# A change to a kernel

A Trainium2 kernel in Tile. Each change is traced through the code before it is run; then its result is given, and at the end why.

## The inputs

From the reference program:

~~~python
D_MODEL = 1024
BATCH = 1
SEQ = 256
DEPTH = 2
D_MIX = D_MODEL
D_RG = D_MIX // 2
RG_BLOCKS = 8
RG_BLOCK_W = D_RG // RG_BLOCKS
CONV_W = 4
RG_C = 8.0
GLA_HEADS = 4
GLA_VD = D_MIX - D_RG
GLA_KD = GLA_VD // 2
GLA_DK = GLA_KD // GLA_HEADS
GLA_DV = GLA_VD // GLA_HEADS
GLA_RANK = 16
GLA_TAU = 16.0
GLA_CHUNK = 64
D_IN = 2 * D_RG + 2 * GLA_KD + 2 * GLA_VD + GLA_RANK
D_FF = 2816
N_EXPERTS = 8
TOP_K = 2
N_DENSE = (DEPTH + 1) // 2
N_MOE = DEPTH // 2
EPS = 1e-6
DEPTH_2 = 1
GRID_W = 64
CTX_LEN = 256
HEAD_DIM = 64
A_HEADS = 4
R_HEADS = 4
R_DK = 64
R_DV = 128
A_QK = A_HEADS * 2 * HEAD_DIM
A_V = A_HEADS * 2 * HEAD_DIM
R_QK = R_HEADS * R_DK
R_V = R_HEADS * R_DV
D_IN_2 = 2 * A_QK + A_V + 2 * R_QK + 2 * R_V
D_MIX_2 = A_V + R_V
Q_BLOCK = 128
RET_CHUNK = 128
ROPE_BASE = 10000.0
N_EXPERTS_2 = 64
N_GROUPS = 8
TOPK_GROUPS = 4
TOP_K_2 = 8
D_EXPERT = D_MODEL // 4
D_SHARED = D_MODEL // 4
ROUTED_SCALE = 2.5
MOE_BLOCK = 128
NORM_EPS = 1e-6
_drawn_inputs = setup_inputs
def setup_inputs(seed=0):
    out = dict(first_inputs(seed))
    for name, value in second_inputs(seed + 1).items():
        if name != "x":
            out[name + "_2"] = value
    return out
def setup_inputs(seed=0):
    import zlib
    import numpy as np
    out = dict(_drawn_inputs(seed))
    spreads = {}
    factors = {'rg_ba': 31.975,
     'rg_bx': 6.36,
     'lambda_q2_2': 3.128,
     'lambda_k2_2': 8.0,
     'dattn_norm_g_2': 3.303,
     'ret_norm_g_2': 3.69}
    for name, (base, spread) in spreads.items():
        noise = np.random.default_rng([zlib.crc32(name.encode()), seed]).standard_normal(out[name].shape)
        drawn = base * np.exp(spread * noise) if base else spread * noise
        out[name] = __import__('jax').numpy.asarray(drawn.astype(out[name].dtype))
    for name, factor in factors.items():
        out[name] = (out[name] * factor).astype(out[name].dtype)
    return out
~~~

## The kernel

This version passes the check below. Parts that the changes do not touch are left out, as marked.

~~~python
import numpy as np
from contextlib import ExitStack
import concourse.bass as bass
import concourse.tile as tile
from concourse import mybir
F32 = mybir.dt.float32
F32R = mybir.dt.float32r
I32 = mybir.dt.int32
U32 = mybir.dt.uint32
AF = mybir.ActivationFunctionType
OP = mybir.AluOpType
AX = mybir.AxisListType
PSUM = bass.MemoryType.PSUM
# ... lines 14 to 45 left out
def _ccols():
    o = 0
    for name, n in (("id", 128), ("tri", 128), ("ones", 128), ("iota", 128), ("causal", 64), ("lt8", 64),
# ... lines 49 to 53 left out
def _consts():
# ... lines 55 to 60 left out
    put("ones", np.ones((128, 128)))
    put("tri", (p[:, None] < p[None, :]).astype(np.float32))
    put("iota", np.broadcast_to(p[None], (128, 128)))
    put("causal", ((p[:, None] % 64) <= p[None, :64]).astype(np.float32))
    lt = (np.arange(8)[None, :] < np.arange(8)[:, None]).astype(np.float32)
    put("lt8", np.broadcast_to(lt.reshape(1, 64), (128, 64)))
# ... lines 67 to 73 left out
    put("cap", np.broadcast_to(cap[None], (128, 64)))
    return c
def _consts2():
    p = np.arange(128, dtype=np.float32)
    rel = p[None, :] - p[:, None]
    one = np.ones((128, 1), np.float32)
# ... lines 80 to 82 left out
def _rope():
    f32 = np.float32
    t = np.arange(256)
    rows = (t // 64).astype(f32)
    cols = (t % 64).astype(f32)
    inv = np.power(f32(10000.0), -np.arange(16, dtype=f32) / f32(16)).astype(f32)
    ang = np.stack([rows[:, None] * inv, cols[:, None] * inv], 1).astype(f32)
# ... lines 90 to 109 left out
def layout(I):
    I = {k: np.asarray(v) for k, v in I.items()}
# ... lines 112 to 152 left out
    A["fg"] = np.stack([np.broadcast_to(I["final_g"], (128, 1024)),
                        np.broadcast_to(I["final_norm_g_2"], (128, 1024))])
# ... lines 155 to 175 left out
    put("ret", np.concatenate([np.broadcast_to(v[None], (64, 4)) for v in (rf, rb)]))
    put("dg", I["dattn_norm_g_2"].reshape(128, 1))
    put("rg", I["ret_norm_g_2"].reshape(128, 1))
    put("rbias", np.broadcast_to(I["router_bias_2"].reshape(1, 64), (128, 64)))
    put("retb", np.broadcast_to(np.concatenate([rf, rb])[None], (128, 8)))
    A["lq"] = np.broadcast_to(np.concatenate([I[n + "_2"].reshape(64) for n in
# ... lines 182 to 195 left out
        self.k, self.order, self.at = k, [], 0
# ... lines 197 to 259 left out
class K:
    def __init__(self, ctx, tc, I, out, dbg=None, stop=None):
        self.ctx, self.tc, self.nc, self.I, self.out = ctx, tc, tc.nc, I, out
        self.dbg, self.stop = dbg or {}, stop
        nc = tc.nc
        self.V, self.S, self.G, self.T = nc.vector, nc.scalar, nc.gpsimd, nc.tensor
# ... lines 266 to 281 left out
    def split(self, w, eng=None):
        hi = self.sb.tile([128, 1024], F32R, name="whi", tag="whi", bufs=NSPLIT)
        lo = self.sb.tile([128, 1024], F32R, name="wlo", tag="wlo", bufs=NSPLIT)
        self.S.copy(hi, w)
# ... lines 286 to 289 left out
    def mm3(self, out, x, w, start, stop):
        mm = self.T.matmul
        mm(out, x[0], w[0], start=start, stop=False, skip_group_check=True)
        mm(out, x[0], w[1], start=False, stop=False, skip_group_check=True)
        mm(out, x[1], w[0], start=False, stop=stop, skip_group_check=True)
    def fill(self, n=1, other=1):
        while self.fillers and (n > 0 and self.ring.can_get() if self.fillers[0][0] else other > 0):
            weights, f = self.fillers.pop(0)
            f()
            n -= weights
            other -= not weights
    def setup(self, pp):
        nc, sb, V, S = self.nc, self.sb, self.V, self.S
        I = self.I
        self.par = sb.tile([128, NPAR], F32, name="par")
        nc.scalar.dma_start(self.par, I["par"])
        lq = pp.tile([128, 4, 64], F32, name="lq")
        nc.scalar.dma_start(lq, I["lq"].rearrange("p (a b) -> p a b", a=4))
        self.x = sb.tile([128, 2, 1024], F32, name="x")
        nc.scalar.dma_start(self.x, I["x"].rearrange("(t p) d -> p t d", p=128))
        self.cst = sb.tile([128, NCST], F32, name="cst")
        nc.scalar.dma_start(self.cst, I["cst"])
        self.mhalf = sb.tile([128, 8], F32, name="mhalf")
        V.memset(self.mhalf, -0.5)
        self.cT = []
        for k, src in enumerate((("c",), ("c2", "cc"))):
            t = sb.tile([128, 8, 32], F32, name="cT%d" % k)
            a = sb.tile([128, 8 * len(src)], F32, name="cs%d" % k)
            for j, n in enumerate(src):
                S.activation(out=a[:, 8 * j:8 * j + 8], in_=self.p(n), func=AF.Silu)
                w = 32 // len(src)
                V.tensor_copy(t[:, :, j * w:(j + 1) * w],
                              a[:, 8 * j:8 * j + 8].unsqueeze(2).broadcast_to([128, 8, w]))
            self.cT.append(t)
        self.ident = self.c("id")
        self.ones = self.c("ones")
        n = 20
        lo = PAR["lam"][0]
        v = self.par[:, lo:lo + n]
        t = [pp.tile([128, n], F32, name="sp%d" % i) for i in range(7)]
        nv, al, e, s, s2, a, m = t
        V.tensor_scalar(out=nv, in0=v, scalar1=-1.0, scalar2=None, op0=OP.mult)
        V.tensor_tensor(out=al, in0=v, in1=nv, op=OP.max)
        S.activation(out=e, in_=al, func=AF.Exp, scale=-1.0)
        V.tensor_scalar(out=a, in0=e, scalar1=2.0, scalar2=None, op0=OP.add)
        V.reciprocal(out=s, in_=a)
        V.tensor_tensor(out=s, in0=s, in1=e, op=OP.mult)
        V.tensor_tensor(out=s2, in0=s, in1=s, op=OP.mult)
        V.tensor_scalar(out=a, in0=s2, scalar1=1.0 / 17, scalar2=1.0 / 15, op0=OP.mult, op1=OP.add)
        for k in (13, 11, 9, 7, 5, 3, 1):
            V.tensor_tensor(out=a, in0=a, in1=s2, op=OP.mult)
            V.tensor_scalar(out=a, in0=a, scalar1=1.0 / k, scalar2=None, op0=OP.add)
        V.tensor_tensor(out=a, in0=a, in1=s, op=OP.mult)
        V.tensor_scalar(out=m, in0=nv, scalar1=0.0, scalar2=None, op0=OP.max)
        self.sp = sb.tile([128, n], F32, name="sp")
        V.scalar_tensor_tensor(out=self.sp, in0=a, scalar=2.0, in1=m, op0=OP.mult, op1=OP.add)
        self.sp2 = sb.tile([128, 8], F32, name="sp2")
        V.tensor_scalar(out=self.sp2, in0=self.sp[:, :8], scalar1=2.0, scalar2=None, op0=OP.mult)
        self.nsp4 = sb.tile([128, 8], F32, name="nsp4")
        V.tensor_scalar(out=self.nsp4, in0=self.sp[:, :8], scalar1=-4.0, scalar2=None, op0=OP.mult)
        self.lg = sb.tile([128, 12], F32, name="lg")
        V.tensor_scalar(out=self.lg, in0=self.sp[:, 8:20], scalar1=-1.0, scalar2=None, op0=OP.mult)
        self.rbh = sb.tile([128, 16], F32, name="rbh")
        lo = PAR["rb0"][0]
        V.tensor_scalar(out=self.rbh, in0=self.par[:, lo:lo + 16], scalar1=0.5, scalar2=None, op0=OP.mult)
        self.gnh = sb.tile([128, 4], F32, name="gnh")
        lo = PAR["gn0"][0]
        V.tensor_scalar(out=self.gnh[:, 0:2], in0=self.par[:, lo:lo + 2], scalar1=0.5, scalar2=None, op0=OP.mult)
        V.tensor_scalar(out=self.gnh[:, 2:3], in0=self.p("dg"), scalar1=0.8, scalar2=None, op0=OP.mult)
        V.tensor_scalar(out=self.gnh[:, 3:4], in0=self.p("rg"), scalar1=0.5, scalar2=None, op0=OP.mult)
        pr = pp.tile([128, 2, 64], F32, name="lpr")
        V.tensor_tensor(out=pr, in0=lq[:, 0:2], in1=lq[:, 2:4], op=OP.mult)
        l2 = pp.tile([128, 2], F32, name="l2")
        V.reduce_sum(out=l2, in_=pr, axis=AX.X)
        S.activation(out=l2, in_=l2, func=AF.Exp)
        self.nlam = sb.tile([128, 1], F32, name="nlam")
        V.tensor_tensor(out=self.nlam, in0=l2[:, 1:2], in1=l2[:, 0:1], op=OP.subtract)
        lam_init = 0.8 - 0.6 * float(np.exp(-0.3 * 0))
        V.tensor_scalar(out=self.nlam, in0=self.nlam, scalar1=-lam_init, scalar2=None, op0=OP.add)
    def ada_piece(self, st, b, i, al):
        T, sb, l = self.T, self.sb, st["l"]
        k0, n = ADA[b]
        if b == 0 and i == 0:
            st["bada"] = sb.tile([12, 512], F32, name="bada", tag="bada", bufs=1)
            self.nc.scalar.dma_start(st["bada"], self.I["bada"][l])
            st["mod"] = sb.tile([128, 32], F32, name="mod%d" % l, tag="mod", bufs=2)
        if i == 0:
# ... lines 377 to 392 stand in the diff
        pt = al([128, 4, 128])
        for j in range(4):
            T.transpose(pt[:, j, :], rows[:, 128 * j:128 * j + 128], self.ident)
        v = pt.rearrange("p j (g r) -> p g j r", r=32)
        m = st["mod"][:, 8 * b:8 * b + 16]
        nm = ((("mix0", "mix1", "g1"), ("ffn0", "ffn1", "g2"))[b // 2])[l]
        V.tensor_copy(m.rearrange("p (g j) -> p g j", g=4), v[:, :, :, 0])
        mods = [("12"[b // 2], m)]
        if b == 0 and l == 2:
            mc = sb.tile([128, 16], F32, name="modc")
            V.tensor_copy(mc.rearrange("p (g j) -> p g j", g=4), v[:, :, :, 16])
            mods.append(("c", mc))
        for k, m in mods:
            A = st["A" + k] = sb.tile([128, 8], F32, name="A" + k, tag="A" + k, bufs=1 if k == "c" else 2)
            V.scalar_tensor_tensor(out=A, in0=m[:, 8:16], scalar=1.0, in1=self.p(nm), op0=OP.add, op1=OP.mult)
            st["B" + k] = m[:, 0:8]
    def ada_gate(self, st, b, al, j):
        nm = "gm" if b == 1 else "gf"
# ... lines 411 to 417 stand in the diff
            return pool.tile(shape, F32, name="ada", tag=tag, bufs=bufs)
        def al2(shape):
            ps, tag, bufs = self.spare
            return ps.tile(shape, F32, name="ada", tag=tag, bufs=bufs)
        jobs, rest = [], []
        for st, b in todo:
            for i in range(2 * ADA[b][1]):
                jobs.append((True, lambda st=st, b=b, i=i: self.ada_piece(st, b, i, al)))
                if rest and i % 2 == 0:
                    jobs.append(rest.pop(0))
            while rest:
                jobs.append(rest.pop(0))
            if b % 2 == 0:
                rest = [(False, lambda st=st, b=b: self.ada_cols(st, b, al2))]
            else:
                rest = [(False, lambda st=st, b=b, j=j: self.ada_gate(st, b, al2, j)) for j in range(2)]
        return jobs + rest
    def rms(self, v, n):
        r = self.sb.tile([128, 8], F32, name="rstd", tag="rstd", bufs=2)
        self.G.tensor_tensor(out=r[:, :n], in0=v, in1=self.mhalf[:, :n], op=OP.pow)
        return r
    def msq(self):
        return self.sb.tile([128, 8], F32, name="msq", tag="msq", bufs=4)
    def norm(self, x, xn, ss=None, junk=None, raws=0):
        V, S = self.V, self.S
        v = self.msq()
        if ss is None:
            ss = self.msq()
            sq = [xn[:, 0], xn[:, 1]] if junk is None else junk
            S.activation(out=sq[0], in_=x[:, 0], func=AF.Square, scale=1.0 / 32, accum_out=ss[:, 0:1])
            V.scalar_tensor_tensor(out=sq[1], in0=x[:, 1], scalar=1.0 / 1024, in1=x[:, 1], op0=OP.mult, op1=OP.mult, accum_out=ss[:, 1:2])
            V.tensor_scalar(out=v[:, 0:2], in0=ss[:, 0:2], scalar1=EPS, scalar2=None, op0=OP.add)
        else:
            V.scalar_tensor_tensor(out=v[:, 0:2], in0=ss[:, 0:4:2], scalar=EPS, in1=ss[:, 1:4:2], op0=OP.add, op1=OP.add)
        r = self.rms(v[:, 0:2], 2)
        self.ring.early(1, raws, self.G)
        self.scaled(x, xn, r)
    def scaled(self, x, xn, r):
        V, S = self.V, self.S
        S.activation(out=xn[:, 0, 0:512], in_=x[:, 0, 0:512], func=AF.Copy, scale=r[:, 0:1])
        V.tensor_scalar(out=xn[:, 1], in0=x[:, 1], scalar1=r[:, 1:2], scalar2=None, op0=OP.mult)
        S.activation(out=xn[:, 0, 512:1024], in_=x[:, 0, 512:1024], func=AF.Copy, scale=r[:, 0:1])
    def act_tiles(self):
        hi = self.sb.tile([128, 8, 256], F32R, name="acth", tag="acth", bufs=2)
        lo = self.sb.tile([128, 8, 256], F32R, name="actl", tag="actl", bufs=2)
        return hi, lo
    def put(self, ps, A, B, hi, lo, on_act):
        V, S = self.V, self.S
        n = ps.shape[-1]
        t = self.sb.tile([128, 2, 256], F32, name="putt", tag="putt", bufs=3)[:, 0, :n]
        if on_act:
            S.activation(out=t, in_=ps, func=AF.Identity, bias=B, scale=A)
            S.copy(hi, t)
        else:
            S.activation(out=hi, in_=ps, func=AF.Identity, bias=B, scale=A)
            V.tensor_scalar(out=t, in0=ps, scalar1=A, scalar2=B, op0=OP.mult, op1=OP.add)
        return lambda: V.tensor_tensor(out=lo, in0=t, in1=hi.bitcast(F32), op=OP.subtract)
    def flip_xn(self, xn, ps, tags, dp):
        tag, bufs = tags[dp]
        b = ps.tile([128, 2, 256], F32, name="tps", tag=tag, bufs=bufs)
        for t in range(2):
            for k in range(2):
                d = 2 * dp + k
                self.T.transpose(b[:, k, 128 * t:128 * t + 128], xn[:, t, 128 * d:128 * d + 128], self.ident)
        return b
    def to_T(self, xn, A, B, ps, tags, banks=None):
        hi, lo = self.act_tiles()
        V, S = self.V, self.S
        if banks is None:
            banks = [self.flip_xn(xn, ps, tags, dp) for dp in range(4)]
        tt = {}
        def scaled(dp):
            b = banks[dp]
            t = tt[dp] = self.sb.tile([128, 2, 256], F32, name="putt", tag="putt", bufs=3)
            for k in range(2):
                d = 2 * dp + k
                if dp % 2 == 0:
                    S.activation(out=t[:, k], in_=b[:, k], func=AF.Identity, bias=B[:, d:d + 1], scale=A[:, d:d + 1])
                else:
                    V.tensor_scalar(out=t[:, k], in0=b[:, k], scalar1=A[:, d:d + 1], scalar2=B[:, d:d + 1], op0=OP.mult, op1=OP.add)
        def parts(dp):
            c = slice(2 * dp, 2 * dp + 2)
            S.copy(hi[:, c], tt[dp])
# ... lines 501 to 512 left out
    def proj_T(self, h, ps, w2s=None, after=()):
        for g in range(2):
            wh, wl = w2s[g] if w2s is not None else self.granule()
            for ct in range(2):
                for k in range(4):
# ... lines 518 to 521 left out
                    for i, (a, b) in enumerate(((wh, 0), (wh, 1), (wl, 0))):
                        mm(out, a[:, o:o + 128], h[b][:, d, :], start=(g == 0 and ct == 0 and k == 0 and i == 0),
                           stop=(g == 1 and k == 3 and i == 2), skip_group_check=True)
# ... lines 525 to 535 left out
    def proj_tok256(self, h, ps, w2s, after=()):
        for g in range(2):
            wh, wl = w2s[g]
            for k in range(4):
                d = 4 * g + k
                for t in range(2):
# ... lines 542 to 544 left out
                    for i, (a, b) in enumerate(((0, wh), (0, wl), (1, wh))):
                        mm(ps[:, t, :], x[a], b[:, o:o + 256], start=(d == 0 and t == 0 and i == 0),
                           stop=(d == 7 and i == 2), skip_group_check=True)
# ... lines 548 to 583 left out
    def mixer(self, l, st, h, jobs):
        nc, V, S, T, sb, I = self.nc, self.V, self.S, self.T, self.sb, self.I
        flat = "p a b -> p (a b)"
        with self.pool("mx") as mp, self.pool("mxp", PSUM) as ps:
# ... lines 588 to 601 left out
            for j in range(2):
                b = bank([128, 2, 256], "y")
                self.proj_T(h, b)
                S.copy(up[:, 2 * j:2 * j + 2, 3:259], b)
# ... lines 606 to 608 left out
            S.copy(fh, wfl)
            V.tensor_tensor(out=fl, in0=wfl, in1=fh.bitcast(F32), op=OP.subtract)
            b = bank([128, 512], "t")
            for d in range(8):
                for i, (a, k) in enumerate(((fh, 0), (fh, 1), (fl, 0))):
                    T.matmul(b[:16, :256], a[:, 16 * d:16 * d + 16], h[k][:, d, :], start=(d == 0 and i == 0),
                             stop=(d == 7 and i == 2), skip_group_check=True)
            fT = mp.tile([16, 256], F32, name="fT")
            S.copy(fT, b[:16, :256])
# ... lines 618 to 664 left out
            S.copy(k, bk)
# ... lines 666 to 671 left out
            V.tensor_tensor(out=d1, in0=cs, in1=cs[:, :, 31:32].broadcast_to([128, 8, 64]), op=OP.subtract)
# ... lines 673 to 680 left out
            V.tensor_tensor(out=d2, in0=cs, in1=cs[:, :, 63:64].broadcast_to([128, 8, 64]), op=OP.subtract)
# ... lines 682 to 695 left out
            for t in range(2):
                S.copy(v[:, t], pv[t])
            self.fill(2)
            sps = [bank([128, 2, 2, 64], "y") for _ in range(2)]
            for n in range(4):
                r, t = (n % 2) * 64, n // 2
                for hd in range(4):
                    hb = (hd % 2) * 64
                    T.matmul(sps[hd % 2][r:r + 64, t, hd // 2, :], kl[hb:hb + 64, 4 * (hd // 2) + n, :],
                             q[hb:hb + 64, hd // 2, 64 * n:64 * n + 64], start=True, stop=True, skip_group_check=True)
            kps = bank([128, 2, 256], "t")
            for t in range(2):
                for ct in range(2):
                    T.transpose(kps[:, t, 128 * ct:128 * ct + 128], k[:, ct, 128 * t:128 * t + 128], self.ident)
# ... lines 710 to 719 left out
            for par in range(2):
                for r in (0, 64):
                    V.copy_predicated(out=sT[r:r + 64, :, par, r:r + 64],
                                      mask=mask[r:r + 64].unsqueeze(1).broadcast_to([64, 4, 64]),
                                      data=sps[par][r:r + 64].rearrange("p a b c -> p (a b) c"))
            ket = mp.tile([128, 2, 256], F32, name="ket", tag="zA")
            S.copy(ket, kps)
# ... lines 727 to 742 left out
            for n in range(3):
                r, t = (n % 2) * 64, n // 2
                for hd in range(4):
                    hb = (hd % 2) * 64
                    T.matmul(ups[n % 2][hb:hb + 64, n // 2, hd // 2, :], ket[r:r + 64, t, 64 * hd:64 * hd + 64],
                             v[r:r + 64, t, 128 * hd:128 * hd + 128], start=True, stop=True, skip_group_check=True)
# ... lines 749 to 752 left out
            S.copy(stt[:, 0], ups[0][:, 0])
# ... lines 754 to 760 left out
            for j in range(2):
                c = slice(2 * j, 2 * j + 2)
                V.tensor_tensor(out=hs[:, c], in0=hs[:, c], in1=gl[:, c], op=OP.mult)
                S.copy(cat[0][:, c], hs[:, c])
# ... lines 765 to 774 left out
            for t in range(2):
                for hd in range(4):
                    T.matmul(po[t][:, 128 * hd:128 * hd + 128], sT[:, 2 * t + hd // 2, hd % 2, :], v[:, t, 128 * hd:128 * hd + 128],
                             start=True, stop=False, skip_group_check=True)
                    for n in (2 * t, 2 * t + 1):
                        if n:
                            r = (n % 2) * 64
                            T.matmul(po[t][r:r + 64, 128 * hd:128 * hd + 128], qin[:, hd // 2, hd % 2, 64 * n:64 * n + 64],
                                     stt[:, n - 1, hd // 2, :], start=False, stop=n % 2 == 1, skip_group_check=True)
# ... lines 784 to 802 left out
    def head_norm(self, sq, po, sg, mult=True):
# ... lines 804 to 812 left out
        for t in range(2):
            src = sg[:, t] if mult else po[t]
            V.tensor_tensor(out=sg[:, t].rearrange("p (a b) -> p a b", a=4), in0=src.rearrange("p (a b) -> p a b", a=4),
                            in1=r[:, 4 * t:4 * t + 4].unsqueeze(2).broadcast_to([128, 4, 128]), op=OP.mult)
    def heads_T(self, ps, src, gain, cat, tags):
        V, S, T = self.V, self.S, self.T
        for j in range(2):
            b = ps.tile([128, 2, 256], F32, name="hT", tag=tags[j][0], bufs=tags[j][1])
            for i in range(2):
                for t in range(2):
                    c = 2 * j + i
                    T.transpose(b[:, i, 128 * t:128 * t + 128], src[:, t, 128 * c:128 * c + 128], self.ident)
# ... lines 825 to 829 left out
    def ffn(self, h, nu, ps, finish, pool, nfill, tbufs, mid={}):
        V, S, T = self.V, self.S, self.T
        y = [[ps.tile([128, 512], F32, name="fy", tag="y", bufs=4) for _ in range(2)] for _ in range(2)]
        pend = None
        def second(u, G):
            b = ps.tile([128, 2, 2, 128], F32, name="gT", tag="t", bufs=tbufs)
            for f in range(2):
                for t in range(2):
                    T.transpose(b[:, f, t], G[t][:, 128 * f:128 * f + 128], self.ident)
# ... lines 839 to 841 left out
            S.copy(gh, bf)
# ... lines 843 to 891 left out
    def gather_jobs(self, mp, ps, blocks, moe):
        V, S, T = self.V, self.S, self.T
# ... lines 894 to 908 left out
        def turned():
# ... lines 910 to 912 left out
            for j in range(nb):
                for t in range(2):
                    T.transpose(b[:, j, t], Pf[:, t, 128 * j:128 * j + 128], self.ident)
            PT = mp.tile([128, 2, 2, 128], F32R, name="PT", tag="PT", bufs=3)
            S.copy(PT[:, :nb], b[:, :nb])
            gp = ps.tile([128, 2], F32, name="gp", tag="t", bufs=2)
            for j, blk in enumerate(blocks):
                o = 0
                for col, n in blk:
                    for t in range(2):
                        T.matmul(gp[o:o + n, j:j + 1], Pf[:, t, 128 * j + o:128 * j + o + n], gate[:, t, col:col + 1],
                                 start=t == 0, stop=t == 1, skip_group_check=True)
                    o += n
            gs = mp.tile([128, 2], F32, name="gs", tag="gs", bufs=2)
            S.copy(gs[:, :nb], gp[:, :nb])
# ... lines 928 to 942 left out
        def part(d):
# ... lines 944 to 946 left out
            for t in range(2):
                for xx in (xnh, xnl):
                    T.matmul(b, xx[:, t, 128 * d:128 * d + 128], R["P"][:, t, :n], start=i == 0, stop=i == 3,
                             skip_group_check=True)
# ... lines 951 to 964 left out
    def experts(self, groups, nu, moe, gp, mp, ps, R, extra, tail, lead=()):
        V, S, T = self.V, self.S, self.T
# ... lines 967 to 974 left out
        def second(st):
            G, u, y = st["G"], st["u"], st["y"]
            def flip():
                b = ps.tile([128, 2, 128], F32, name="gT", tag="t", bufs=2)
                for f in range(2):
                    T.transpose(b[:, f], G[:, 128 * f:128 * f + 128], self.ident)
                if st["light"]:
                    st["g"] = mp.tile([128, 2, 128], F32, name="ghf", tag="gh", bufs=2)
                    S.copy(st["g"], b)
                else:
                    gh = mp.tile([128, 2, 128], F32R, name="gh", tag="gh", bufs=2)
                    gl = mp.tile([128, 2, 128], F32R, name="glo", tag="glo", bufs=2)
                    S.copy(gh, b)
                    V.tensor_tensor(out=gl, in0=b, in1=gh.bitcast(F32), op=OP.subtract)
                    st["g"] = (gh, gl)
            def go():
                if st["light"]:
                    w2 = [self.ring.get(), self.ring.get()]
                    g = st["g"]
                    for f in range(2):
                        for cc in range(2):
                            for e in range(2):
                                mm(y[cc][64 * e:64 * e + 64, :], g[:, f, 64 * e:64 * e + 64],
                                   w2[e][:, 1024 * f + 512 * cc:1024 * f + 512 * cc + 512], start=f == 0, stop=f == 1,
                                   skip_group_check=True)
# ... lines 1000 to 1008 left out
        def scatter(st, last=False):
# ... lines 1010 to 1013 left out
            for cc in range(2):
# ... lines 1015 to 1017 left out
                S.copy(yh[:, c], yg[cc])
# ... lines 1019 to 1021 left out
            def job(cc, t):
                c = slice(512 * cc, 512 * cc + 512)
                b = ps.tile([128, 512], F32, name="sc", tag="ty"[t] if last else "t", bufs=(2, 4)[t] if last else 2)
                mm(b, PT[:, j, t], yh[:, c], start=True, stop=False, skip_group_check=True)
                mm(b, PT[:, j, t], yl[:, c], start=False, stop=True, skip_group_check=True)
# ... lines 1027 to 1029 left out
        for gi, blocks in enumerate(groups):
# ... lines 1031 to 1039 left out
            for j, blk in enumerate(blocks):
# ... lines 1041 to 1043 left out
                for u in range(nu):
# ... lines 1045 to 1049 left out
                    for half in range(2):
                        if light:
                            w = [self.ring.get(), self.ring.get()]
                        for k in range(4):
                            d = 4 * half + k
                            if light:
                                for e in range(2):
                                    mm(hb[64 * e:64 * e + 64, :], x[:, d, 64 * e:64 * e + 64],
                                       w[e][:, 512 * k:512 * k + 512], start=d == 0, stop=d == 7, skip_group_check=True)
# ... lines 1059 to 1101 left out
    def dense_fallback(self, n, src, gtab, moe, ps):
        tc, nc, V, S, T = self.tc, self.nc, self.V, self.S, self.T
        xnh, xnl, A, B, gf = [moe[k] for k in ("xnh", "xnl", "A", "B", "gf")]
        mm = T.matmul
        with self.pool("fb") as fp:
            h = self.sb.tile([128, 8, 256], F32, name="hfb", tag="actl", bufs=2)
            for dp in range(4):
                b = ps.tile([128, 2, 256], F32, name="fbt", tag="t", bufs=2)
                for k in range(2):
                    d = 2 * dp + k
                    for t in range(2):
                        o = b[:, k, 128 * t:128 * t + 128]
                        mm(o, xnh[:, t, 128 * d:128 * d + 128].bitcast(F32), self.ident, start=True, stop=False, skip_group_check=True)
                        mm(o, xnl[:, t, 128 * d:128 * d + 128].bitcast(F32), self.ident, start=False, stop=True, skip_group_check=True)
# ... lines 1116 to 1122 left out
            with tc.For_i(0, n) as i:
# ... lines 1124 to 1139 left out
                for t in range(2):
                    b = ps.tile([128, 2, 128], F32, name="fbg", tag="t", bufs=2)
                    for f in range(2):
                        T.transpose(b[:, f], G[:, t, 128 * f:128 * f + 128], self.ident)
                    S.copy(gT, b)
# ... lines 1145 to 1149 left out
    def xn_parts(self, xn, xnh, xnl, t, eng=None):
        self.S.copy(xnh[:, t], xn[:, t])
# ... lines 1152 to 1155 left out
    def router_parts(self, rp, n):
        S, V, w = self.S, self.V, self.rw
        wh = rp.tile([128, 8 * n], F32R, name="rwh")
        wl = rp.tile([128, 8 * n], F32R, name="rwl")
        S.copy(wh, w)
        V.tensor_tensor(out=wl, in0=w, in1=wh.bitcast(F32), op=OP.subtract)
        return wh, wl
    def router(self, rp, ps, wh, wl, n, h):
        S, V, T = self.S, self.V, self.T
        b = ps.tile([128, 512], F32, name="lgT", tag="t", bufs=2)
        for d in range(8):
            for i, (a, k) in enumerate(((wh, 0), (wh, 1), (wl, 0))):
                T.matmul(b[:n, :256], a[:, n * d:n * d + n], h[k][:, d, :], start=(d == 0 and i == 0), stop=(d == 7 and i == 2),
                         skip_group_check=True)
        lT = rp.tile([n, 256], F32, name="lT")
        S.copy(lT, b[:n, :256])
        b2 = ps.tile([128, 2, n], F32, name="lgp", tag="t", bufs=2)
        for t in range(2):
            T.transpose(b2[:, t], lT[:, 128 * t:128 * t + 128], self.ident[:n, :n])
        return b2
    def rank8(self, rp, v):
        V = self.V
        s = [128, 2, 8, 8]
        o, e = v.unsqueeze(2).broadcast_to(s), v.unsqueeze(3).broadcast_to(s)
# ... lines 1180 to 1190 left out
    def moe1(self, st, st2, ss, hcf):
        nc, tc, V, S, T, I = self.nc, self.tc, self.V, self.S, self.T, self.I
        A, B = st["A2"], st["B2"]
        with self.pool("me") as mp, self.pool("mep", PSUM) as ps, self.pool("eg") as gp:
# ... lines 1195 to 1203 left out
            with self.pool("rt") as rp:
# ... lines 1205 to 1211 left out
                S.copy(lg, lgp)
# ... lines 1213 to 1224 left out
                tri, ones = self.c("tri"), self.ones
                T.matmul(b[:, 0], tri, sel[:, 0], start=True, stop=True, skip_group_check=True)
                T.matmul(b[:, 1], ones, sel[:, 0], start=True, stop=False, skip_group_check=True)
                T.matmul(b[:, 1], tri, sel[:, 1], start=False, stop=True, skip_group_check=True)
# ... lines 1229 to 1237 left out
                on = rp.tile([128, 1], F32, name="on")
# ... lines 1239 to 1243 left out
                V.tensor_tensor(out=gate, in0=gate, in1=s.unsqueeze(2).broadcast_to([128, 2, 8]), op=OP.mult)
                for i, f in enumerate(jobs):
                    f()
                    if i == 2:
                        fb = ps.tile([128, 512], F32, name="flp", tag="t", bufs=2)
                        T.matmul(fb[0:1, 0:1], on, ones[:, 0:1], start=True, stop=True)
# ... lines 1250 to 1262 left out
            with tc.If(fl > 0):
                with self.pool("fg") as fp:
                    gtab = fp.tile([128, 2, N1 * NU], F32, name="gtab")
                    V.tensor_tensor(out=ov, in0=ov, in1=gate, op=OP.mult)
                    for t in range(2):
                        V.tensor_copy(gtab[:, t].rearrange("p (a b) -> p a b", b=NU),
                                      ov[:, t].unsqueeze(2).broadcast_to([128, N1, NU]))
                    self.dense_fallback(N1 * NU, I["wm"], gtab, moe, ps)
            with self.pool("ex") as ep:
# ... lines 1272 to 1274 left out
                def parts(k):
# ... lines 1276 to 1278 left out
                    S.copy(out["hc"][0][:, c], hcf[:, c])
# ... lines 1280 to 1290 left out
    def mixer2(self, st, jobs, hc, sx, su):
        nc, V, S, T, sb, I = self.nc, self.V, self.S, self.T, self.sb, self.I
        mm = T.matmul
        with self.pool("m2") as mp, self.pool("m2p", PSUM) as ps:
# ... lines 1295 to 1315 left out
            for j in range(2):
                b = bank([128, 2, 256], "h")
                self.proj_T(hc, b, wk[j], [lambda: self.fill(1)] * 2)
                S.copy(dkT[:, 2 * j:2 * j + 2, 0:256], b)
# ... lines 1320 to 1350 left out
            def flip(ro, dst, scale=1.0):
                b = bank([128, 2, 256], "t")
                for ct in range(2):
                    for t in range(2):
                        T.transpose(b[:, ct, 128 * t:128 * t + 128], ro[:, t, 128 * ct:128 * ct + 128], self.ident)
                S.activation(out=dst, in_=b, func=AF.Copy, scale=scale)
            def value(vt, i, j, hh, w2s, f1, f2):
                b = proj(hh, w2s, f1, f2)
                S.copy(vt[:, i, :, 256 * j:256 * j + 256], b)
# ... lines 1360 to 1379 left out
            for k in range(2):
                V.tensor_tensor(out=ex[:, 4 * k:4 * k + 4], in0=ex[:, 4 * k:4 * k + 4],
                                in1=c2[:, 2 + k:3 + k].broadcast_to([128, 4, 128]), op=OP.mult)
# ... lines 1383 to 1404 left out
            def att_b(u):
                p = st8[u]
                b = bank([128, 4, 128], "t")
                for k in range(4):
                    T.transpose(b[:, k], p[:, 0, 128 * k:128 * k + 128], self.ident)
                aT = st8[u] = mp.tile([128, 4, 128], F32, name="aT", tag="aT")
                S.copy(aT, b)
            def att_c(u):
                hd, t = units[u]
                for k in range(4):
                    mm(oa[t][:, 128 * hd:128 * hd + 128], st8[u][:, k], dv[:, k // 2, k % 2, 128 * hd:128 * hd + 128],
                       start=k == 0, stop=k == 3, skip_group_check=True)
# ... lines 1417 to 1434 left out
            def kv(srcs, tiles):
                k = mp.tile([128, 2, 256], F32, name="kdec", tag="kdec")
                for i, t in enumerate(tiles):
                    V.tensor_tensor(out=k[:, i].rearrange("p (a b) -> p a b", a=4), in0=srcs[:, t].rearrange("p (a b) -> p a b", a=4),
                                    in1=kd[:, 4 * i:4 * i + 4].unsqueeze(2).broadcast_to([128, 4, 64]), op=OP.mult)
                return k
            def kvm(k, i0, tiles):
                b = bank([128, 4, 128], "t")
                for i, t in enumerate(tiles):
                    for hd in range(4):
                        mm(b[64 * i:64 * i + 64, hd], k[:, i, 64 * hd:64 * hd + 64], rv[:, i0, t, 128 * hd:128 * hd + 128],
                           start=True, stop=True, skip_group_check=True)
# ... lines 1447 to 1458 left out
            S.copy(scx, kvm(ka, 0, (0, 1)))
# ... lines 1460 to 1467 left out
            def state_b():
# ... lines 1469 to 1471 left out
                S.copy(S0[0:64], scx[0:64])
                S.copy(S1[64:128], scx[64:128])
                for hd in range(4):
                    V.tensor_scalar(out=ga[:, hd], in0=scx[:, hd], scalar1=gc[:, hd:hd + 1], scalar2=None, op0=OP.mult)
            def keys_T():
                for j in range(2):
                    b = bank([128, 2, 256], "t")
                    for i in range(2):
                        for t in range(2):
                            T.transpose(b[:64, i, 128 * t:128 * t + 128], ro4[:, t, 64 * (2 * j + i):64 * (2 * j + i) + 64], self.ident)
                    S.copy(rkT[:, 2 * j:2 * j + 2], b[:64])
# ... lines 1483 to 1493 left out
            def queries_T(j):
                for hd in (2 * j, 2 * j + 1):
                    b = bank([128, 256], "t")
                    for t in range(2):
                        T.transpose(b[:, 128 * t:128 * t + 128], rq2[:, t, hd].rearrange("p a b -> p (a b)"), self.ident)
                    S.copy(rqT[:, hd], b)
# ... lines 1500 to 1508 left out
            def scores(t):
                s = bank([128, 4, 128], "t")
                for hd in range(4):
                    mm(s[:, hd], rkT[:, hd, 128 * t:128 * t + 128], rqT[0:64, hd, 128 * t:128 * t + 128],
                       start=True, stop=True, skip_group_check=True)
                sT[t] = mp.tile([128, 4, 128], F32, name="rsT", tag=("t1", "aT")[t])
                V.tensor_tensor(out=sT[t], in0=s, in1=Dm, op=OP.mult)
            def queries():
                queries_T(1)
                V.tensor_tensor(out=qdec, in0=rqT.rearrange("p h (t k) -> p h t k", t=2),
                                in1=qd.unsqueeze(2).broadcast_to([128, 4, 2, 128]), op=OP.mult)
# ... lines 1520 to 1522 left out
            def out(t):
                for hd in range(4):
                    o = po[t][:, 128 * hd:128 * hd + 128]
                    mm(o, sT[t][:, hd], rv[:, 1, t, 128 * hd:128 * hd + 128], start=True, stop=False, skip_group_check=True)
                    mm(o, qdec[:, hd, t, :], Sx[t][:, hd, :], start=False, stop=True, skip_group_check=True)
# ... lines 1528 to 1541 left out
    def moe2(self, st, ss):
        nc, tc, V, S, T, I, sb = self.nc, self.tc, self.V, self.S, self.T, self.I, self.sb
        A, B = st["A2"], st["B2"]
        with self.pool("me") as mp, self.pool("mep", PSUM) as ps, self.pool("eg") as gp:
# ... lines 1546 to 1552 left out
            ident = self.ident
            with self.pool("sh") as sp, self.pool("rt") as rp:
# ... lines 1555 to 1570 left out
                V.tensor_tensor(out=sel, in0=sc, in1=self.p("rbias").unsqueeze(1).broadcast_to(s3), op=OP.add)
# ... lines 1572 to 1585 left out
                def b16(a):
                    return a.rearrange("p t g -> p (t g)").unsqueeze(2).broadcast_to(s16)
# ... lines 1588 to 1592 left out
                thr = m8[:, :, 7:8].broadcast_to(s3)
# ... lines 1594 to 1601 left out
                for t in range(2):
                    V.tensor_tensor_scan(out=cum[:, t], data0=self.ones[:, :64], data1=eq[:, t], initial=0.0, op0=OP.mult, op1=OP.add)
# ... lines 1604 to 1619 left out
                def slots():
                    b = ps.tile([128, 512], F32, name="cntp", tag="t", bufs=2)
                    for t in range(2):
                        T.matmul(b[:64, 0:1], mk[:, t], self.ones[:, 0:1], start=t == 0, stop=t == 1, skip_group_check=True)
# ... lines 1624 to 1626 left out
                    V.tensor_scalar(out=dg, in0=ident[:64, :64], scalar1=key, scalar2=None, op0=OP.mult)
                    b = ps.tile([128, 512], F32, name="posT", tag="t", bufs=2)
                    T.matmul(b[:64, 0:256], mk[:, 0], tri2, start=True, stop=False, skip_group_check=True)
                    T.matmul(b[:64, 128:256], mk[:, 1], tri2[:, 0:128], start=False, stop=True, skip_group_check=True)
                    S.copy(posT, b[:64, 0:256])
                def ranks():
                    b = ps.tile([128, 512], F32, name="keyr", tag="t", bufs=2)
                    T.matmul(b[:64, 0:64], self.ones[:64, :64], dg, start=True, stop=True)
# ... lines 1635 to 1643 left out
                for t in range(2):
                    T.transpose(b[:64, 128 * t:128 * t + 128], sc[:, t], ident)
                S.copy(gT, b[:64, 0:256])
                b = ps.tile([128, 512], F32, name="ordp", tag="t", bufs=2)
                T.matmul(b[0:1, 0:64], pm[:, 0:1], perm, start=True, stop=True, skip_group_check=True)
                T.matmul(b[0:1, 64:128], cnt, perm, start=True, stop=True, skip_group_check=True)
# ... lines 1650 to 1656 left out
                for i, a in enumerate((posT, gT)):
                    for t in range(2):
                        T.matmul(b[:, i, t], a[:, 128 * t:128 * t + 128], perm, start=True, stop=True, skip_group_check=True)
# ... lines 1660 to 1679 left out
            with tc.If(fl > 0):
                with self.pool("fg") as fp:
                    gtab = fp.tile([128, 2, N2], F32, name="gtab")
                    V.tensor_tensor(out=gtab, in0=pos, in1=self.c("cap").unsqueeze(1).broadcast_to([128, 2, 64]), op=OP.is_ge)
                    V.tensor_tensor(out=gtab, in0=gtab, in1=gate, op=OP.mult)
                    b = ps.tile([128, 512], F32, name="fb1", tag="t", bufs=2)
                    T.transpose(b[:64, 0:64], perm, ident[:64, :64])
                    for t in range(2):
                        T.transpose(b[:64, 128 + 128 * t:256 + 128 * t], gtab[:, t], ident)
                    pT = fp.tile([64, 384], F32, name="pT")
                    S.copy(pT[:, 0:64], b[:64, 0:64])
                    S.copy(pT[:, 128:384], b[:64, 128:384])
                    b = ps.tile([128, 2, 64], F32, name="fb2", tag="t", bufs=2)
                    for t in range(2):
                        T.matmul(b[:, t], pT[:, 128 + 128 * t:256 + 128 * t], pT[:, 0:64], start=True, stop=True, skip_group_check=True)
# ... lines 1695 to 1733 left out
        I, nc = self.I, self.nc
# ... lines 1735 to 1756 left out
        I = self.I
# ... lines 1758 to 1848 left out
    arrays, I = {}, {}
# ... lines 1850 to 1852 left out
        I[name] = nc.dram_tensor(f"in_{name}_dram", a.shape, mybir.dt.from_np(a.dtype), kind="ExternalInput").ap()
# ... lines 1854 to 1859 left out
~~~

## The check

Each version is built for the chip and then run in the instruction-level simulator with its race detector on. The run must end, and the outputs must be finite and agree with the reference within bounds. A version can fail by a data race, a semaphore race, a deadlock, NaN or inf, wrong values, a read of memory that it has not written, or a refusal by the build. The simulator fills memory that was never written with NaN and refuses most reads of bytes that still belong to an earlier tile. Tile gives a tile its slot at its first write; tiles of one tag take their slots in the order in which the code first writes them, while other ready work may be reordered; a deadlock over slots is found when the kernel is built.

## Change 1, to the kernel above

~~~diff
--- before.py
+++ after.py
@@ -377,16 +377,15 @@
             st["acc"] = al([128, 512])
         w = self.ring.get()
         for j in range(4):
-            g, d = j % n, 4 // n * i + j // n
-            T.matmul(st["acc"][32 * g:32 * g + 32, :], self.cT[l // 2][:, d, :], w[:, 512 * j:512 * j + 512],
-                     start=d == 0, stop=False, skip_group_check=True)
+            T.matmul(st["acc"][32 * j:32 * j + 32, :], self.cT[l // 2][:, 4 // n * i + j // n, :], w[:, 512 * j:512 * j + 512],
+                     start=i == 0, stop=i == 2 * n - 1 and j >= n, skip_group_check=True)
         if i == 2 * n - 1:
             for g in range(n):
                 o = CST["sel"][0] + 32 * (k0 + g)
                 T.matmul(st["acc"][32 * g:32 * g + 32, :], self.cst[0:12, o:o + 32],
                          st["bada"], start=False, stop=True, skip_group_check=True)
             rows = st["rows", b] = sb.tile([128, 512], F32, name="adrow", tag="adrow", bufs=1)
-            self.S.copy(rows[:32 * n], st["acc"][:32 * n])
+            self.S.copy(rows, st["acc"])
     def ada_cols(self, st, b, al):
         T, V, sb, l = self.T, self.V, self.sb, st["l"]
         rows = st["rows", b]
@@ -411,7 +410,9 @@
         if j == 0:
             st[nm] = self.sb.tile([128, 1024], F32, name=nm, tag=nm, bufs=1)
         pb = al([128, 512])
-        self.T.matmul(pb, self.ones[32 * j:32 * j + 1, :], st["rows", b][32 * j:32 * j + 1, :], start=True, stop=True)
+        for k in range(2):
+            o = 32 * (j + 2 * k)
+            self.T.matmul(pb, self.ones[o:o + 1, :], st["rows", b][o:o + 1, :], start=k == 0, stop=k == 1)
         self.S.copy(st[nm][:, 512 * j:512 * j + 512], pb)
     def ada_jobs(self, todo, pool, tag="a", bufs=1):
         def al(shape):
~~~

### Trace

1. The diff, hunk by hunk.
- Hunk 1a, `ada_piece` matmul: output group `g = j % n` becomes group `j` of PSUM tile `st["acc"]` [128, 512]; the `cT` chunk index is unchanged; `start` becomes `i == 0`; `stop` is set on the last piece for `j >= n`.
- Hunk 1b: the ScalarE copy into `rows` (tag "adrow") covers 128 partitions instead of `32 * n`.
- Hunk 2, `ada_gate`: one matmul into `pb` becomes two accumulating ones, at partitions `o = 32 * (j + 2 * k)` of `ones` and `rows`.

2. The value of n. `ADA` is left out. `ada_cols` views the transposed rows as `"p j (g r) -> p g j r", r=32` and copies `g=4` groups, so even b has n = 4. `ada_gate` runs `for j in range(2)` for 1024 columns, so odd b has n = 2. The index check agrees: n = 4 gives i = 0..7 and d = i; n = 2 gives i = 0..3 and d = 2i + j // 2, which is 0..7.

3. Even b, n = 4. Here `j % n` equals j, and d == 0 is the same as i == 0. `j >= 4` never holds, so `stop` stays False until the bias matmul. `rows[:128]` is the whole tile. This path emits the same instructions as before.

4. Odd b, n = 2, accumulation by hand. At i = 0: j = 0 sends d = 0 to partitions 0-31, j = 1 sends d = 0 to 32-63, j = 2 sends d = 1 to 64-95, j = 3 sends d = 1 to 96-127, all with start. At i = 1 the chunks are d = 2, 2, 3, 3; at i = 3 they are 6, 6, 7, 7, with stop on j = 2, 3. Does one start clear another group's bits? The Trainium skill, "PSUM — Partial Sum Buffer", gives the zero region as the bank times the quadrants written, and each group has its own quadrant. The four groups are independent. Output at partition 96 is also a listed column position, and n = 4 already writes there.

5. Bias and copy. `for g in range(n)` adds the bias to groups 0 and 1 only, once per column half, and stops them. All four quadrants were written over 512 columns at i = 0, so `self.S.copy(rows, st["acc"])` reads only written PSUM. `rows` was already [128, 512], so SBUF use is unchanged.

6. The gate sum. For j = 0, o = 0 and 64; for j = 1, o = 32 and 96. Column half 0 is group 0 (even d, plus bias) plus group 2 (odd d); half 1 is group 1 plus group 3. For l // 2 = 1, `cT` holds "c2" in columns 0-15, so row o of each group is the same conditioning vector as before. `ones` is 128 by 128 of 1.0, valid at every o. If the two matmuls accumulate cleanly, the values match.

7. Operand legality at o = 64 and 96. `self.ones[o:o + 1, :]` and `rows[o:o + 1, :]` start at the same partition. The Trainium skill, "TensorE: Matmul & The Clock Gate", allows row positions 0, 32, 64 and 96, taken from the operands' start partition. By that rule o = 96 is legal; the same page mentions an unsupported quadrant 3 for a bus-to-column mapping, which leaves a small risk of refusal.

8. Ordering of the two gate matmuls. Each has K = 1, so k = 0 runs in row tile 0 and k = 1 in row tile 64 (j = 0), or 32 and 96 (j = 1). Both write all 128 partitions and all 512 fp32 columns of `pb`, one 2 KiB bank, same quadrants. Is the second ordered after the first? They are neighbours on TensorE with no instruction between them. Matmuls start and end in program order, yet those in distinct row tiles run concurrently, a few nanoseconds apart. The Trainium skill, "PSUM — Partial Sum Buffer", says different row tiles must not access one bank at once, that software has to synchronise them, and that such writes raise the collision error at four or more columns. Tile gives two TensorE instructions queue order only, which does not cover writes from different row tiles into one bank. The old code issued one matmul per `pb` tile. The new loop has no wait, and both writes share one tile, so the writes collide.

9. Remaining neighbours. The `acc` matmuls use K = 128, with column tiles on disjoint partitions, and their bias matmuls are unchanged. `self.S.copy(st[nm][...], pb)` is a cross-engine read that Tile orders after both writes. No pool tag, buffer count or allocation order changes, so slots give no deadlock.

10. Weighing. Accumulation flags, written memory and arithmetic close in steps 3 to 6. A refusal at row position 96 would come first, at the build, but step 7 finds it allowed. The unordered pair of step 8 is present on every schedule, at the first `ada_gate` call (b = 1, j = 0, row tiles 0 and 64 into the bank of `pb`). The forecast is a PSUM bank conflict reported as a data race.

Verdict before the run: it fails with a data race (chance of passing: 12 in 100).

### Result

The version failed with a data race.

~~~text
PsumBankConflict: PSUM bank conflict (core 0): PE WRITE(ada_576) and the earlier PE WRITE(ada_576) both use PSUM bank 5, partitions 0-31, and nothing orders them: the earlier instruction is PE instruction #249 and engine PE is only synchronized with PE instructions through #244. PSUM collision: two Tensor Engine matmuls from different row tiles (stationary operands at SBUF partitions 0 and 64, tiling mode 32x128) write the same PSUM bank quadrant (partitions 0-127 and 0-127) without ordering. The PE array runs different row tiles of one tiling mode concurrently; on trn2 this is NRT error 1004 (PSUM_COLLISION) at 4 or more fp32 columns per matmul and silently wrong sums at 1-2 columns.
Prior Instruction I-577 :  PE Matmult wait:S[Activation_49]>=38 out=[dt.float32@ada_576_set:[[512, 128], [1, 512]]] in=[dt.float32@adrow_450_set:[[512, 1], [1, 512]], dt.float32@cst_69_set+256:[[1092, 1], [1, 128]]] start_tensor_calc=True stop_tensor_calc=False tile_size=(32, 128) tile_position=(0, 0) 
Current Instruction I-578 :  PE Matmult out=[dt.float32@ada_576_set:[[512, 128], [1, 512]]] in=[dt.float32@adrow_450_set+32768:[[512, 1], [1, 512]], dt.float32@cst_69_set+70144:[[1092, 1], [1, 128]]] start_tensor_calc=False stop_tensor_calc=True tile_size=(32, 128) tile_position=(64, 0)  update:S[PE_49]+=2
~~~

## Trying a fix

Step 8 found it. PE #249 (I-577, tile position 0) and I-578 (position 64) are the j = 0 pair in `ada_gate`, writing `ada_576` in bank 5. PE is synchronized only through #244. The j = 1 pair, at 32 and 96, repeats the slip. A repair can order each pair.

~~~diff
--- before.py
+++ after.py
@@ -413,6 +413,10 @@
         for k in range(2):
             o = 32 * (j + 2 * k)
-            self.T.matmul(pb, self.ones[o:o + 1, :], st["rows", b][o:o + 1, :], start=k == 0, stop=k == 1)
-        self.S.copy(st[nm][:, 512 * j:512 * j + 512], pb)
+            self.T.matmul(pb, self.ones[o:o + 1, :], st["rows", b][o:o + 1, :], start=True, stop=True)
+            half = st[nm][:, 512 * j:512 * j + 512]
+            if k == 0:
+                self.S.copy(half, pb)
+            else:
+                self.V.tensor_tensor(out=half, in0=half, in1=pb, op=OP.add)
     def ada_jobs(self, todo, pool, tag="a", bufs=1):
         def al(shape):
~~~

The ScalarE copy waits for the first matmul, and the second overwrites `pb`, so it waits for that copy. This orders the row tiles for both j. VectorE then adds the second group in fp32, with one PSUM input. `pb` remains one tile, so no slot count changes. The remaining risks are row position 96, which the build accepted but the stopped run may not have reached, and a later fault in the four-group `acc`. Both look small. Chance of passing: 88 in 100.

The patched version passed the check.

The run confirms that the write at the second row tile, ordered behind the ScalarE copy, clears the check with both `ada_piece` edits kept; the patched version was not run on a chip. The patch cures the fault. It gives up accumulation of the two gate rows in PSUM: the second matmul waits for the copy, and VectorE does the sum. The printed lines show no other place to mend.

## Why change 1 failed

The deciding rule stands in the page that step 8 cites: different row tiles of one tiling mode must not write one bank quadrant unless software orders them. Before the change, one matmul per `pb` tile left no pair within one tile to order.

The fault is real on a chip: the same page reports error 1004 at four or more fp32 columns per matmul, and these write 512 (not run on a chip).

The trace in hindsight. Step 8 decided it.

Step 2 inferred n = 4 and n = 2 with `ADA` left out; the results are consistent with that. Step 6 took the shape of `ones` from `_consts`, where it is printed.

The doubt of step 7 is settled for the build and the simulator: the patched version keeps the j = 1 matmul at o = 96, and it was built and passed. Row tile 96 on a chip is not run. The patched version also keeps both `ada_piece` edits and the same sum of rows, now added on VectorE, which is consistent with steps 3 to 6, though no run tested either edit alone.

To carry over. When a change adds a matmul, accumulating or not, that writes a PSUM bank which another matmul also writes, compare the start partitions of the operands of the two. In one tiling mode with a short contraction, different starts mean different row tiles, and these must not write one bank quadrant on queue order alone.
